# A change to a kernel

A Trainium2 kernel in Tile. Each change is traced through the code before it is run; then its result is given, and at the end why.

## The inputs

From the reference program:

~~~python
D_MODEL = 1024
BATCH = 1
SEQ = 128
DEPTH = 1
DEC_BATCH = 1
DEC_SEQ = 512
PAST_LEN = 128
GRID_W = 64
N_HEADS = 8
HEAD_K = 128
HEAD_V = 128
QK_DIM = N_HEADS * HEAD_K
V_DIM = N_HEADS * HEAD_V
QKV_DIM = 2 * QK_DIM + V_DIM
CHUNK = 64
SHORT_CONV = 5
CONV_DIM = 512
CONV_WIDTH = 31
FF_DIM = ((8 * D_MODEL // 3 + 255) // 256) * 256
IN_DIM = QKV_DIM + V_DIM + 4 * N_HEADS + 2 * CONV_DIM + 2 * D_MODEL
SPLITS = (QKV_DIM, QKV_DIM + V_DIM, QKV_DIM + V_DIM + 4 * N_HEADS,
          QKV_DIM + V_DIM + 4 * N_HEADS + 2 * CONV_DIM)
EPS = 1e-6
kernel_name = "hybrid_deltanet_conformer_diffusion_step"
_first_inputs = setup_inputs
_narrow_inputs = setup_inputs
~~~

The reference program's inputs, by name, type and shape:

~~~text
x_prompt: float32 [1, 128, 1024]
x_sample: float32 [1, 512, 1024]
state_delta: float32 [1, 1, 2, 8, 128, 128]
c: float32 [1, 1024]
c_ctx: float32 [1024]
w_ada: float32 [1, 1024, 6144]
b_ada: float32 [1, 6144]
norm1: float32 [1, 1024]
w_in: float32 [1, 1024, 7200]
conv_qkv: float32 [1, 5, 3072]
a_log: float32 [1, 2, 8]
dt_bias: float32 [1, 2, 8]
norm_o: float32 [1, 128]
w_a_out: float32 [1, 1024, 1024]
conv_dw: float32 [1, 31, 512]
b_dw: float32 [1, 512]
ln_g: float32 [1, 512]
ln_b: float32 [1, 512]
w_b_out: float32 [1, 512, 1024]
w_o: float32 [1, 1024, 1024]
norm2: float32 [1, 1024]
w_gu: float32 [1, 1024, 5632]
w_down: float32 [1, 2816, 1024]
norm_f: float32 [1024]
~~~

## The kernel

This version passes the check below. Parts that the changes do not touch are left out, as marked.

~~~python
import math
from contextlib import ExitStack
from itertools import chain
import concourse.bass as bass
from concourse import mybir
from concourse.masks import make_identity
from concourse._compat import with_exitstack
F32 = mybir.dt.float32
F32R = mybir.dt.float32r
F16 = mybir.dt.float16
I32 = mybir.dt.int32
AF = mybir.ActivationFunctionType
ALU = mybir.AluOpType
PSUM = bass.MemoryType.PSUM
DRAM = bass.MemoryType.DRAM
P = 128
D = 1024
NK = D // P
H = 8
NCH = 5
COLS = 644
HALF = 322
OFF = [0, 130, 258, 386, 514]
SPANS = [(0, 128), (130, 512)]
FF = 2816
NF = FF // P
CW = 31
EPS = 1e-6
NEG = -1.0e30
C_Z, C_AB, C_GLU, C_GATE = 3072, 4096, 4128, 5152
GRP = ((0, 4), (4, 1))
CONV_RATE = 5
PRI_A, PRI_B = 800, 400
def chain_late(make):
    yield from make()
@with_exitstack
def hybrid_step(ctx, tc, I, O, dbg=None):
    nc = tc.nc
    es = ctx.enter_context
    V, S_, G, PE = nc.vector, nc.scalar, nc.gpsimd, nc.tensor
    sb = es(tc.tile_pool(name="sb", bufs=1))
    dr = es(tc.tile_pool(name="dr", bufs=1, space=DRAM))
    ps = es(tc.tile_pool(name="ps", bufs=4, space=PSUM))
    BUFS = {"wr": 2, "wl": 2, "wh": 2, "sub": 3, "H": 4, "K": 4, "Q": 3, "C": 4, "F": 2, "dd": 4, "v2": 3, "S": 2, "y32": 2}
    SIZE = {"wr": 1024, "wl": 1024, "wh": 1024, "sub": 1024, "H": 4 * COLS, "K": 4 * COLS,
            "Q": 4 * COLS, "C": 2 + COLS, "F": COLS, "dd": 256, "v2": 512, "S": 512, "y32": 512}
    def T_(tag, name, dt=F32, cols=None):
        return sb.tile([P, cols or SIZE[tag]], dt, tag=tag, name=name, bufs=BUFS[tag])
    def const(name, shape, dt=F32):
        return sb.tile(list(shape), dt, name=name, bufs=1)
    def mm_ps():
        return ps.tile([P, 512], F32, tag="mm", name="mm")
    def sm_ps(dt=F32):
        return ps.tile([P, 512], dt, tag="sm", name="sm")
    def g3(ap, a):
        return ap.rearrange("p (a b) -> p a b", a=a)
    def bc(ap, shape):
        return ap.to_broadcast(shape)
    def dump(name, ap):
        if dbg is not None and name in dbg:
            nc.sync.dma_start(out=dbg[name], in_=ap.bitcast(F32) if ap.dtype == F32R else ap)
    def split(hi, lo, x, lo_eng=None):
        S_.activation(hi, x, AF.Copy)
        (lo_eng or V).tensor_tensor(out=lo, in0=x, in1=hi.bitcast(F32), op=ALU.subtract)
    def order(ins, before):
        tc.add_manual_dep(ins.ins, before.ins.name,
                          mybir.DependencyInfo(mybir.DependencyClass.NoSync, mybir.DependencyReason.DATA),
                          reason="order")
    def load_w(src, lo_eng=None, after=None):
        a, b = src.shape[1], src.shape[2]
        n = a * b
        wr = T_("wr", "wr")
        ld = nc.sync.dma_start(out=g3(wr[:, :n], a), in_=src)
        if after is not None:
            order(ld, after)
        wh = T_("wh", "wh", F32R)
        wl = T_("wl", "wl", F32R)
        split(wh[:, :n], wl[:, :n], wr[:, :n], lo_eng or G)
        return g3(wh[:, :n], a), g3(wl[:, :n], a)
    def cols_of(w, c0, n=P):
        return w[:, c0:c0 + n].rearrange("(k p) c -> p k c", p=P)
    def proj(w, xh, xl, nk):
        pp = (mm_ps(), mm_ps())
        wh, wl = w
        for kt in range(nk):
            for j, (a, b) in enumerate(((wh, xh), (wh, xl), (wl, xh))):
                for hf in range(2):
                    PE.matmul(pp[hf][:, :HALF], a[:, kt, :],
                              b[kt // 4][:, kt % 4, hf * HALF:(hf + 1) * HALF],
                              start=(kt == 0 and j == 0), stop=(kt == nk - 1 and j == 2))
        return pp
    def halves(pp, ap):
        for hf in range(2):
            yield pp[hf][:, :HALF], ap[:, hf * HALF:(hf + 1) * HALF]
    def rms_scale(out, ss, n):
        V.tensor_scalar(out=out, in0=ss, scalar1=1.0 / n, scalar2=EPS, op0=ALU.mult, op1=ALU.add)
        G.tensor_tensor(out=out, in0=out, in1=bc(mhalf, list(out.shape)), op=ALU.pow)
    x_rows = [I["x_prompt"][0]] + [I["x_sample"][0, 128 * i:128 * i + 128] for i in range(4)]
    w_in, w_ada = I["w_in"][0], I["w_ada"][0]
    wao, wbo, wo, wgu, wd = (I[k][0] for k in ("w_a_out", "w_b_out", "w_o", "w_gu", "w_down"))
    def load_x(n):
        t = T_("Q", f"x{n}")
        x3 = g3(t[:, :2560], NCH)
        c = slice(512 * n, 512 * n + 512)
        nc.sync.dma_start(out=x3[:, 0, :], in_=I["x_prompt"][0][:, c])
        nc.sync.dma_start(out=x3[:, 1:, :], in_=I["x_sample"][0][:, c].rearrange("(i p) c -> p i c", p=P))
        return x3
    rows = T_("dd", "rows")[:, :P]
    G.memset(rows, 0.0)
    for k, (nm, n) in enumerate((("c_ctx", 8), ("c", 8), ("norm1", 8), ("norm2", 8))):
        src = I[nm] if nm == "c_ctx" else I[nm][0]
        nc.sync.dma_start(out=rows[8 * k:8 * k + 8, :], in_=src.rearrange("(a b) -> a b", b=P))
    xs = [load_x(0), load_x(1)]
# ... lines 114 to 129 left out
    gdr = dr.tile([2, 2, D], F32, name="gdr")
    gcd = dr.tile([2, H, NCH, P], F32, name="gcd")
    ogd = dr.tile([H, P, COLS], F32, name="ogd")
    zd = dr.tile([H, P, COLS], F32, name="zd")
    tgd = dr.tile([2 * NK, P, COLS], F32, name="tgd")
    ucd = dr.tile([4, P, COLS], F32, name="ucd")
    atd = dr.tile([2, 2, NCH, P, 2, P], F32, name="atd")
# ... lines 137 to 159 left out
    for n in range(2):
        for i in range(NCH):
# ... lines 162 to 167 left out
            if i % 2 == 0:
                S_.activation(dst, g3(pt, 4), AF.Copy)
            else:
                V.tensor_copy(dst, g3(pt, 4))
    for pr in range(4):
        ws = []
        for j in range(2):
            w = T_("K" if j == 0 else "Q", f"wada{pr}{j}")[:, :2048].rearrange("p (k c) -> p k c", k=NK)
            nc.sync.dma_start(out=w, in_=cols_of(w_ada, 1024 * j + 256 * pr, 256))
            ws.append(w)
# ... lines 178 to 233 left out
    NY = NCH * 32
# ... lines 235 to 241 left out
    def exact_exp(out, x, tmp):
        n = x.shape[1]
        k, r, u = (tmp[:, j * n:(j + 1) * n] for j in range(3))
        ki = tmp[:, 3 * n:4 * n].bitcast(I32)
        V.tensor_scalar(out=r, in0=x, scalar1=-87.0, scalar2=87.0, op0=ALU.max, op1=ALU.min)
        V.tensor_scalar(out=k, in0=r, scalar1=1.4426950408889634, scalar2=12582912.0, op0=ALU.mult, op1=ALU.add)
        V.tensor_scalar(out=k, in0=k, scalar1=12582912.0, scalar2=None, op0=ALU.subtract)
# ... lines 249 to 255 left out
    for c0, cn in GRP:
# ... lines 257 to 261 left out
        V.tensor_scalar(out=y[:, c0:c0 + cn, 1, :], in0=pt[:, :cn, 32:48], scalar1=-1.0, scalar2=None, op0=ALU.mult)
    V.scalar_tensor_tensor(out=ex[:, :NY], in0=yf, scalar=-1.0, in1=yf, op0=ALU.mult, op1=ALU.min)
    etmp = T_("sub", "etmp")
    exact_exp(ex, ex, etmp)
# ... lines 266 to 271 left out
    NT = 8
# ... lines 273 to 279 left out
    NG = 2 * H * NCH
    def v4(ap):
        return ap.rearrange("p (d h c) -> p d h c", d=2, h=H)
# ... lines 283 to 293 left out
    for d in range(2):
        sg = 1 if d == 0 else -1
        a, b = (0, -1) if d == 0 else (0, -1)
        G.affine_select(out=tri[:, 0, d, :], in_=tri[:, 0, d, :], pattern=[[sg, P]], compare_op=ALU.is_ge,
                        fill=0.0, base=0, channel_multiplier=-sg)
        G.affine_select(out=tri[:, 1, d, :], in_=tri[:, 1, d, :], pattern=[[-sg, P]], compare_op=ALU.is_gt,
                        fill=0.0, base=0, channel_multiplier=sg)
        G.affine_select(out=tri[:, 2, d, :], in_=tri[:, 2, d, :], pattern=[[0, P]], compare_op=ALU.is_ge,
                        fill=0.0, base=(63 if d == 0 else -64), channel_multiplier=-sg)
        G.affine_select(out=maskadd[:, d, :], in_=maskadd[:, d, :], pattern=[[sg, P]], compare_op=ALU.is_ge,
                        fill=NEG, base=0, channel_multiplier=-sg)
        o4 = off16[:, d, :].rearrange("p (b r) -> p b r", b=4)
        G.affine_select(out=o4, in_=o4, pattern=[[32 * sg, 4], [0, 32]], compare_op=ALU.is_gt, fill=0.0,
                        base=(0 if d == 0 else -31), channel_multiplier=-sg)
    V.tensor_tensor(out=tri[:, 2], in0=tri[:, 0], in1=tri[:, 2], op=ALU.subtract)
    dec = const("dec", [P, 3, NG])
# ... lines 310 to 312 left out
    for d in range(2):
        r = slice(40 * d, 40 * d + 40)
        for k in range(3):
            PE.matmul(pg[:, 80 * k + 40 * d:80 * k + 40 * d + 40], tri[:, k, d, :], g[:, r], start=True, stop=True)
    ones = T_("dd", "ones")[:, :P]
    G.memset(ones, 1.0)
    PE.matmul(pg[:, 240:320], ones, g, start=True, stop=True)
    V.tensor_copy(gc, pg[:, 160:240])
    V.tensor_tensor(out=bcol, in0=lb, in1=gc, op=ALU.subtract)
# ... lines 322 to 336 left out
    NX = 3
    L16 = [const(f"L16{i}", [P, 4, P], F16) for i in range(6)]
    XA = [const(f"XA{i}", [P, 4, P], F16) for i in range(NX)]
    XB = [const(f"XB{i}", [P, 4, P], F16) for i in range(NX)]
    for t in XA + XB:
        G.memset(t, 0.0)
    def proj_in(col, after=None):
        return proj(load_w(cols_of(w_in, col), after=after), hh, hl, NK)
    def conv_silu(pp, ct, out):
# ... lines 346 to 356 left out
        S_.activation(ci[:, :n], acc[:, :n], AF.Tanh, scale=0.5)
        out = acc if out is None else out
        V.scalar_tensor_tensor(out=out[:, :n], in0=ci[:, :n], scalar=1.0, in1=acc[:, :n], op0=ALU.add, op1=ALU.mult)
        return out
    def t_chunks(src, fn):
        for c0, cn in GRP:
            pt = g3(sm_ps(), 4)
            for c in range(cn):
                PE.transpose(pt[:, c, :], src(c0 + c), ident)
            fn(c0, cn, pt[:, :cn, :])
    sj = const("sj", [P, P], F16)
    class Head:
        pass
    def head_qkv(h, T):
        kt_ = T_("K", "K")
        k3 = kt_.rearrange("p (a b) -> p a b", a=4)
        T.q2 = k3[:, 0, :]
        T.kT, T.ktok, T.vtok = (k3[:, j, :640].rearrange("p (c i) -> p c i", c=NCH) for j in (1, 2, 3))
        ssq = sb.tile([P, 2, NCH], F32, tag="ssq", name="ssq", bufs=4)
        T.rn = rn = sb.tile([P, 2, NCH], F32, tag="rn", name="rn", bufs=4)
        got = G.memset(k3[:, 3, 640:], 0.0)
        def take(j, keep):
            def fn(c0, cn, pt):
                for c in range(cn):
                    S_.activation(sj, pt[:, c, :], AF.Square, accum_out=ssq[:, j, c0 + c:c0 + c + 1])
                if keep is not None:
                    S_.activation(keep[:, c0:c0 + cn, :], pt, AF.Copy)
            return fn
        def norm(j):
            V.tensor_scalar(out=rn[:, j], in0=ssq[:, j], scalar1=4 * EPS, scalar2=None, op0=ALU.add)
            G.tensor_tensor(out=rn[:, j], in0=rn[:, j], in1=bc(mhalf, [P, NCH]), op=ALU.pow)
        k2 = conv_silu(proj_in(1024 + 128 * h, got), 8 + h, None)
        flush()
        yield 7.0
        pp = proj_in(128 * h, got)
        t_chunks(lambda c: k2[:, OFF[c]:OFF[c] + P], take(1, T.ktok))
        norm(1)
        V.tensor_tensor(out=T.ktok, in0=T.ktok, in1=bc(rn[:, 1, :].unsqueeze(2), [P, NCH, P]), op=ALU.mult)
        conv_silu(pp, h, T.q2)
        yield 9.0
        pp = proj_in(2048 + 128 * h, got)
        t_chunks(lambda c: T.q2[:, OFF[c]:OFF[c] + P], take(0, None))
        norm(0)
        t_chunks(lambda c: T.ktok[:, c, :],
                 lambda c0, cn, pt: S_.activation(T.kT[:, c0:c0 + cn, :], pt, AF.Copy))
        v2 = conv_silu(pp, 16 + h, None)
        late.append(lambda: t_chunks(
            lambda c: v2[:, OFF[c]:OFF[c] + P],
            lambda c0, cn, pt: S_.activation(T.vtok[:, c0:c0 + cn, :], pt, AF.Copy, scale=0.5)))
        yield 9.0
    late = []
    def flush():
        while late:
            late.pop(0)()
    def v5(t):
        return t[:, :2560].rearrange("p (d h c i) -> p d h c i", d=2, h=2, c=NCH)
    def pair_prep(p, TT, R):
# ... lines 414 to 416 left out
        for j_ in range(2):
            h = 2 * p + j_
            T = TT[j_]
# ... lines 420 to 427 left out
            for c0 in range(0, NCH, 2):
                pt = g3(sm_ps(), 4)
                cc = range(c0, min(c0 + 2, NCH))
                for c in cc:
                    j = 2 * (c - c0)
                    PE.matmul(pt[:, j, :], T.kT[:, c, :], T.kT[:, c, :], start=True, stop=True)
                    PE.matmul(pt[:, j + 1, :], T.kT[:, c, :], T.q2[:, OFF[c]:OFF[c] + P], start=True, stop=True)
                for c in cc:
                    j = 2 * (c - c0)
# ... lines 437 to 440 left out
            for d in range(2):
                v = Bn[:, d, j_]
                G.affine_select(out=v, in_=v, pattern=[[0, NCH], [1, P]], compare_op=ALU.not_equal, fill=-1.0,
                                base=0, channel_multiplier=-1)
            yield 12.0
        Cc = T_("sub", "Cc").rearrange("p (n c) -> p n c", n=32)
        G.memset(Cc[:, 20:, :], 0.0)
# ... lines 448 to 451 left out
        M = T_("sub", "M").rearrange("p (n c) -> p n c", n=32)
        V.transpose(out=M, in_=Cc.rearrange("p n c -> p c n"))
        Xf = T_("sub", "X")
        X = Xf.rearrange("p (n c) -> p n c", n=32)
        G.affine_select(out=X, in_=M, pattern=[[1, 32], [-1, 32]], compare_op=ALU.is_gt, fill=0.0, base=0,
                        channel_multiplier=0)
        tmp = sb.tile([P, 256], F32, tag="stmp", name="stmp", bufs=1)
# ... lines 459 to 465 left out
        T1 = T_("sub", "T1").rearrange("p (n c) -> p n c", n=32)
        T2 = T_("sub", "T2").rearrange("p (n c) -> p n c", n=32)
        V.transpose(out=T1, in_=X.rearrange("p r c -> p c r"))
        V.transpose(out=T2, in_=X)
        yield 25.0
        Bd = Bt[:, :2560].rearrange("p (d n i) -> p d n i", d=2, n=10)
        def invert(k, lane):
# ... lines 473 to 475 left out
            if k < 4:
# ... lines 477 to 480 left out
                def v(t):
                    return t
            else:
                parts = ((0, 2, 0, 8), (2, 2, 1, 8))
                B4, off = Bd[:, :, 8:10, :], off16.unsqueeze(2)
                shape = [P, 2, 2, P]
                def v(t):
                    return t.rearrange("p (a b) i -> p a b i", a=2)
            blocks = [B4[:, j, :] if k < 4 else B4[:, j // 2, j % 2, :] for j in range(4)]
            G.tensor_tensor(out=v(ct), in0=B4, in1=bc(off, shape), op=ALU.mult)
            for o, cnt, d, n0 in parts:
                n0 += 10 * d
                for b in range(4):
                    r = slice(32 * b, 32 * b + 32)
                    for dst, src in ((xa, T1 if d == 0 else T2), (xb, T2 if d == 0 else T1)):
                        S_.activation(dst[r, o:o + cnt, 32 * b:32 * b + 32],
                                      src[r, :, n0:n0 + cnt].rearrange("p o n -> p n o"), AF.Copy)
            yield
            def mm4(lhs, rhs):
                pt = g3(sm_ps(), 4)
                for j in range(4):
                    PE.matmul(pt[:, j, :], lhs[j], rhs[:, j, :], start=True, stop=True)
                return pt
            def l4(t):
                return [t[:, j, :] for j in range(4)]
            S_.activation(a, mm4(l4(ct), xa), AF.Copy)
            S_.activation(atr, mm4(l4(xa), ct), AF.Copy)
            yield
            V.tensor_tensor(out=zt, in0=mm4(l4(a), xb), in1=xb, op=ALU.add)
            S_.activation(a2, mm4(l4(atr), a), AF.Copy)
            yield
            V.tensor_tensor(out=yt, in0=mm4(l4(a2), zt), in1=zt, op=ALU.add)
            yield
            ptr = g3(sm_ps(F16), 4)
            for j in range(4):
                PE.transpose(ptr[:, j, :], yt[:, j, :], ident16)
            y32 = g3(T_("y32", "y32"), 4)
            S_.activation(y32, ptr, AF.Copy)
            yield
            V.tensor_tensor(out=rr, in0=mm4(blocks, y32), in1=bc(ident.unsqueeze(1), [P, 4, P]), op=ALU.add)
            yield
            V.tensor_tensor(out=B4, in0=v(mm4(l4(rr), yt)), in1=v(yt), op=ALU.add)
            yield
        lanes = [chain(*(invert(k, lane) for k in range(lane, 5, NX))) for lane in range(NX)]
        while lanes:
            for ln in list(lanes):
                if next(ln, 0) == 0:
                    lanes.remove(ln)
                else:
                    yield 1.5
        R.Y1 = Bn
    def pair_scan(p, TT, R):
        Y1 = R.Y1
        R.oacc = oacc = sb.tile([P, 2, NCH, P], F32, tag="oacc", name="oacc", bufs=1)
        S = None
        seen = set()
        DJ = [(d, j) for d in range(2) for j in range(2)]
        def q4(ap):
            return ap.rearrange("p (d j i) -> p d j i", d=2, j=2)
        for step in range(NCH):
            ck = (0, 0) if step == 0 else (step, NCH - step)
            first = step == 0
            at = q4(aux_at[step % 2])
            for d in range(2):
                nc.sync.dma_start(out=at[:, d], in_=atd[p % 2, d, ck[d]])
            if step == 1:
                S = q4(T_("S", "S"))
                for d in range(2):
                    nc.sync.dma_start(out=S[:, d], in_=I["state_delta"][0, 0, d, 2 * p:2 * p + 2]
                                      .rearrange("h k v -> k h v"))
            if not first:
                r = q4(T_("v2", "r"))
                pr = q4(sm_ps())
                for d, j in DJ:
                    PE.matmul(pr[:, d, j, :], TT[j].kT[:, ck[d], :], S[:, d, j, :], start=True, stop=True)
                for d, j in DJ:
                    c, h = ck[d], 2 * p + j
                    V.scalar_tensor_tensor(out=r[:, d, j, :], in0=pr[:, d, j, :], scalar=neg_eg[:, d, h, c:c + 1],
                                           in1=TT[j].vtok[:, c, :], op0=ALU.mult, op1=ALU.add)
                pq = q4(sm_ps())
                for d, j in DJ:
                    PE.matmul(pq[:, d, j, :], TT[j].q2[:, OFF[ck[d]]:OFF[ck[d]] + P], S[:, d, j, :],
                              start=True, stop=True)
                for d, j in DJ:
                    c, h = ck[d], 2 * p + j
                    if (j, c) not in seen:
                        seen.add((j, c))
                        S_.activation(oacc[:, j, c, :], pq[:, d, j, :], AF.Copy, scale=eg[:, d, h, c:c + 1])
                    else:
                        V.scalar_tensor_tensor(out=oacc[:, j, c, :], in0=pq[:, d, j, :], scalar=eg[:, d, h, c:c + 1],
                                               in1=oacc[:, j, c, :], op0=ALU.mult, op1=ALU.add)
            pv = q4(sm_ps())
            for d, j in DJ:
                rhs = TT[j].vtok[:, ck[d], :] if first else r[:, d, j, :]
                PE.matmul(pv[:, d, j, :], Y1[:, d, j, ck[d], :], rhs, start=True, stop=True)
            vn = q4(T_("v2", "vn"))
            S_.activation(vn, pv, AF.Copy)
            if step != NCH - 1:
                vw = q4(T_("v2", "vw"))
                for d in range(2):
                    V.tensor_tensor(out=vw[:, d], in0=pv[:, d],
                                    in1=bc(wk[:, d, 2 * p:2 * p + 2, ck[d]:ck[d] + 1], [P, 2, P]), op=ALU.mult)
                pS = q4(sm_ps())
                for d, j in DJ:
                    PE.matmul(pS[:, d, j, :], TT[j].ktok[:, ck[d], :], vw[:, d, j, :], start=True, stop=True)
                Sn = q4(T_("S", "Sn"))
                if first:
                    S_.activation(Sn, pS, AF.Copy)
                    for d in range(2):
                        nc.sync.dma_start(out=O["new_state_delta"][0, 0, d, 2 * p:2 * p + 2]
                                          .rearrange("h k v -> k h v"), in_=Sn[:, d])
                else:
                    for d, j in DJ:
                        V.scalar_tensor_tensor(out=Sn[:, d, j, :], in0=S[:, d, j, :],
                                               scalar=egl[:, d, 2 * p + j, ck[d]:ck[d] + 1], in1=pS[:, d, j, :],
                                               op0=ALU.mult, op1=ALU.add)
                    S = Sn
            po = q4(sm_ps())
            for d, j in DJ:
                PE.matmul(po[:, d, j, :], at[:, d, j, :], vn[:, d, j, :], start=True, stop=True)
            for d in range(2):
                o = oacc[:, :, ck[d], :]
                if first and d == 0:
                    S_.activation(o, po[:, d], AF.Copy)
                else:
                    V.tensor_tensor(out=o, in0=po[:, d], in1=o, op=ALU.add)
            yield 10.0
    def pair_out(p, TT, R):
        oacc = R.oacc
        so = sb.tile([P, 3, 2, NCH], F32, tag="so", name="so", bufs=2)
        sso, cq, fo = so[:, 0], so[:, 1], so[:, 2]
        for j in range(2):
            for c in range(NCH):
                S_.activation(sj, oacc[:, j, c, :], AF.Square, accum_out=sso[:, j, c:c + 1])
            V.tensor_scalar(out=cq[:, j, :], in0=TT[j].rn[:, 0, :], scalar1=128.0 ** -0.5, scalar2=None, op0=ALU.mult)
        V.tensor_tensor(out=fo, in0=cq, in1=cq, op=ALU.mult)
        V.tensor_tensor(out=fo, in0=fo, in1=sso, op=ALU.mult)
        V.tensor_scalar(out=fo, in0=fo, scalar1=1.0 / 128, scalar2=EPS, op0=ALU.mult, op1=ALU.add)
        G.tensor_tensor(out=fo, in0=fo, in1=bc(mhalf.unsqueeze(2), [P, 2, NCH]), op=ALU.pow)
        V.tensor_tensor(out=fo, in0=fo, in1=cq, op=ALU.mult)
        for j in range(2):
            V.tensor_tensor(out=oacc[:, j], in0=oacc[:, j], in1=bc(fo[:, j].unsqueeze(2), [P, NCH, P]), op=ALU.mult)
        yield 3.0
        for j in range(2):
            t = T_("C", "onT")
            G.memset(t[:, 128:130], 0.0)
            G.memset(t[:, 642:644], 0.0)
            pl = sm_ps()
            for c in range(1, NCH):
                PE.transpose(pl[:, 128 * c - 128:128 * c], oacc[:, j, c, :], ident)
            S_.activation(t[:, 130:642], pl, AF.Copy, scale=vC[:, 72:73])
            pl = sm_ps()
            PE.transpose(pl[:, :P], oacc[:, j, 0, :], ident)
            S_.activation(t[:, 0:128], pl[:, :P], AF.Copy, scale=vC[:, 72:73])
            nc.sync.dma_start(out=ogd[2 * p + j], in_=t[:, :COLS])
            yield 4.0
    def tap(k, t4):
        return vB[:, 4 * k + t4:4 * k + t4 + 1]
    def glu(t4):
        u = T_("F", "u")
        tu = T_("C", "tu")[:, :COLS]
        for s, d in halves(proj_in(C_GLU + 512 + 128 * t4), tu):
            S_.activation(d, s, AF.Tanh, scale=0.5)
        yield 7.0
        for hf, (s, d) in enumerate(halves(proj_in(C_GLU + 128 * t4), u)):
            V.scalar_tensor_tensor(out=d, in0=tu[:, hf * HALF:(hf + 1) * HALF], scalar=1.0, in1=s,
                                   op0=ALU.add, op1=ALU.mult)
        conv_q.append(glu_conv(t4, u))
        yield 7.0
    def glu_conv(t4, u):
        acc = T_("F", "uacc")
        V.tensor_scalar(out=acc, in0=u, scalar1=tap(15, t4), scalar2=vB[:, 124 + t4:125 + t4],
                        op0=ALU.mult, op1=ALU.add)
        ug = u[:, 130:642].rearrange("p (r w) -> p r w", w=64)
        ag = acc[:, 130:642].rearrange("p (r w) -> p r w", w=64)
        for k in range(CW):
            dl = k - 15
            if dl == 0:
                continue
            a0, a1 = max(0, -dl), max(0, dl)
            V.scalar_tensor_tensor(out=acc[:, a0:128 - a1], in0=u[:, a0 + dl:128 - a1 + dl], scalar=tap(k, t4),
                                   in1=acc[:, a0:128 - a1], op0=ALU.mult, op1=ALU.add)
            if t4 < 2:
                V.scalar_tensor_tensor(out=ag[:, :, a0:64 - a1], in0=ug[:, :, a0 + dl:64 - a1 + dl],
                                       scalar=tap(k, t4), in1=ag[:, :, a0:64 - a1], op0=ALU.mult, op1=ALU.add)
            elif abs(dl) < 8:
                lo, hi = 130 + 64 * a0, 642 - 64 * a1
                V.scalar_tensor_tensor(out=acc[:, lo:hi], in0=u[:, lo + 64 * dl:hi + 64 * dl], scalar=tap(k, t4),
                                       in1=acc[:, lo:hi], op0=ALU.mult, op1=ALU.add)
            yield
        nc.sync.dma_start(out=ucd[t4], in_=acc)
    conv_q = []
    def conv_some(n):
        while n > 0 and conv_q:
            if next(conv_q[0], 0) is None:
                n -= 1
            else:
                conv_q.pop(0)
    def gate_z(h):
        pz = proj_in(C_Z + 128 * h)
        t = T_("C", "tz")[:, :COLS]
        for s, d in halves(pz, t):
            S_.activation(d, s, AF.Tanh, scale=0.5)
        for s, d in halves(pz, t):
            V.scalar_tensor_tensor(out=d, in0=d, scalar=1.0, in1=s, op0=ALU.add, op1=ALU.mult)
        nc.sync.dma_start(out=zd[h], in_=t)
        yield 7.0
    def gate_m(m):
        t = T_("C", "tgt")[:, :COLS]
        for s, d in halves(proj_in(C_GATE + 128 * m), t):
            S_.activation(d, s, AF.Tanh, scale=0.5)
        nc.sync.dma_start(out=tgd[m], in_=t)
        yield 7.0
    def ada_round(r):
        pa = sm_ps()
        for kt in range(NK):
            for hf in range(2):
                w = T_("sub", "wada")
                c0 = 2048 * r + 1024 * hf
                nc.sync.dma_start(out=w, in_=w_ada[128 * kt:128 * kt + 128, c0:c0 + 1024])
                for g in range(2):
                    gg = 2 * hf + g
                    PE.matmul(pa[32 * gg:32 * gg + 32, :], sc[:, kt, :], w[:, 512 * g:512 * g + 512],
                              start=(kt == 0), stop=(kt == NK - 1), tile_position=(0, 32 * gg))
            if kt % 2 == 1:
                yield 4.0
        br = T_("C", "br")[:, :512]
        for g in range(4):
            c0 = 2048 * r + 512 * g
            nc.sync.dma_start(out=br[32 * g:32 * g + 32, :], in_=I["b_ada"][0, c0:c0 + 512].partition_broadcast(32))
        V.tensor_tensor(out=br, in0=pa, in1=br, op=ALU.add)
        pt = g3(sm_ps(), 4)
        for cc in range(4):
            PE.transpose(pt[:, cc, :], br[:, 128 * cc:128 * cc + 128], ident)
        for q in range(2):
            if r == 1:
                V.tensor_copy(mod2B[:, 4 * q:4 * q + 4, :], pt[:, :, 64 + 32 * q:66 + 32 * q])
                nc.sync.dma_start(out=gdr[0, :, 512 * q:512 * q + 512], in_=br[32 * q:32 * q + 2, :])
            else:
                V.scalar_tensor_tensor(out=mod2A[:, 4 * q:4 * q + 4, :], in0=pt[:, :, 32 * q:32 * q + 2], scalar=1.0,
                                       in1=bc(vC[:, 24 + 4 * q:28 + 4 * q].unsqueeze(2), [P, 4, 2]),
                                       op0=ALU.add, op1=ALU.mult)
                nc.sync.dma_start(out=gdr[1, :, 512 * q:512 * q + 512], in_=br[64 + 32 * q:66 + 32 * q, :])
        yield 4.0
    aux = T_("Q", "aux")
    aux_at = [aux[:, 512 * k:512 * k + 512] for k in range(2)]
    L16 += [aux[:, 1024 + 256 * k:1280 + 256 * k].bitcast(F16).rearrange("p (a b) -> p a b", a=4) for k in range(6)]
    TT = [Head() for _ in range(H)]
    for h in range(2):
        for _ in head_qkv(h, TT[h]):
            pass
    flush()
    FILL = [[gate_z(h) for h in range(5)],
            [gate_z(5), gate_z(6), gate_z(7), gate_m(0), gate_m(1)],
            [glu(0), glu(1), gate_m(2)],
            [glu(2), glu(3)] + [gate_m(m) for m in range(3, 9)],
            [ada_round(1)] + [gate_m(m) for m in range(9, 16)]]
    def with_priority(gen, off):
        while True:
            with tc.high_priority(offset=off):
                w = next(gen, None)
            if w is None:
                return
            yield w
    def weave(*streams):
        live = list(streams)
        while live:
            st = min(live, key=lambda t: t[1])
            w = next(st[0], None)
            if w is None:
                live.remove(st)
                continue
            st[1] += w
            if st[2]:
                flush()
                conv_some(CONV_RATE)
    Rs = [Head() for _ in range(4)]
    for p in range(-1, 4):
        A, B, M = [], [], [*FILL[p + 1]]
        if p >= 0:
            T2 = TT[2 * p:2 * p + 2]
            A = [with_priority(chain(pair_scan(p, T2, Rs[p]), chain_late(lambda: pair_out(p, T2, Rs[p]))), PRI_A)]
        if p < 3:
            B = [with_priority(pair_prep(p + 1, TT[2 * p + 2:2 * p + 4], Rs[p + 1]), PRI_B)]
        heads = [head_qkv(2 * p + 4 + j, TT[2 * p + 4 + j]) for j in range(2)] if p < 2 else []
        stA, stB = [chain(*A), 0.0, False], [chain(*B), 0.0, False]
        def late_heads():
            for w in stA[0]:
                pass
            for hd in heads:
                yield from hd
            flush()
        weave(stA, stB, [chain(*M, late_heads()), 0.0, True])
    conv_some(1000)
    uc = g3(T_("Q", "uc"), 4)
    for t4 in range(4):
        nc.sync.dma_start(out=uc[:, t4, :], in_=ucd[t4])
    for i in range(NCH):
        pt = sm_ps()
        for t4 in range(4):
            PE.transpose(pt[:, 128 * t4:128 * t4 + 128], uc[:, t4, OFF[i]:OFF[i] + P], ident)
        st = sb.tile([P, 10], F32, tag="st", name="st", bufs=2)
        V.bn_stats(out=st[:, 0:6], in_=pt)
        V.bn_aggr(out=st[:, 6:8], in_=st[:, 0:6])
        V.tensor_scalar(out=st[:, 8:9], in0=st[:, 7:8], scalar1=EPS, scalar2=None, op0=ALU.add)
        G.tensor_tensor(out=st[:, 8:9], in0=st[:, 8:9], in1=mhalf, op=ALU.pow)
        z = T_("v2", "zn")
        V.tensor_scalar(out=z, in0=pt, scalar1=st[:, 6:7], scalar2=st[:, 8:9], op0=ALU.subtract, op1=ALU.mult)
        p2 = sm_ps()
        for t4 in range(4):
            PE.transpose(p2[:, 128 * t4:128 * t4 + 128], z[:, 128 * t4:128 * t4 + 128], ident)
        for t4 in range(4):
            S_.activation(uc[:, t4, OFF[i]:OFF[i] + P], p2[:, 128 * t4:128 * t4 + 128], AF.Identity,
                          scale=vC[:, 64 + t4:65 + t4], bias=vC[:, 68 + t4:69 + t4])
    G.memset(uc[:, :, 128:130], 0.0)
    G.memset(uc[:, :, 642:644], 0.0)
    sh = [g3(T_("Q", "sh", F32R), 4)]
    sl = [g3(T_("Q", "sl", F32R), 4)]
    for t4 in range(4):
        t = T_("F", "tsw")
        S_.activation(t, uc[:, t4, :], AF.Tanh)
        V.scalar_tensor_tensor(out=t, in0=t, scalar=1.0, in1=uc[:, t4, :], op0=ALU.add, op1=ALU.mult)
        split(sh[0][:, t4, :], sl[0][:, t4, :], t)
    dump("sconv", sh[0])
    oh = [g3(T_("K", f"oh{q}", F32R), 4) for q in range(2)]
    ol = [g3(T_("K", f"ol{q}", F32R), 4) for q in range(2)]
    for h in range(H):
        t = T_("C", "zin")[:, :COLS]
        nc.sync.dma_start(out=t, in_=zd[h])
        on = T_("C", "on")[:, :COLS]
        nc.sync.dma_start(out=on, in_=ogd[h])
        V.tensor_tensor(out=on, in0=on, in1=t, op=ALU.mult)
        split(oh[h // 4][:, h % 4, :], ol[h // 4][:, h % 4, :], on)
    adas = ada_round(2)
    mh = [g3(T_("H", f"mh{q}", F32R), 4) for q in range(2)]
    ml = [g3(T_("H", f"ml{q}", F32R), 4) for q in range(2)]
    for m in range(NK):
        ta, tb = T_("C", "ta")[:, :COLS], T_("F", "tb")
        nc.sync.dma_start(out=ta, in_=tgd[m])
        nc.sync.dma_start(out=tb, in_=tgd[NK + m])
        for t, y in ((ta, proj(load_w(cols_of(wao, 128 * m)), oh, ol, NK)),
                     (tb, proj(load_w(cols_of(wbo, 128 * m)), sh, sl, 4))):
            for s, d in halves(y, t):
                V.scalar_tensor_tensor(out=d, in0=d, scalar=1.0, in1=s, op0=ALU.add, op1=ALU.mult)
        V.tensor_tensor(out=ta, in0=ta, in1=tb, op=ALU.add)
        split(mh[m // 4][:, m % 4, :], ml[m // 4][:, m % 4, :], ta)
        next(adas, 0)
    for _ in adas:
        pass
    for q in range(2):
        dump(f"m{q}", mh[q])
    x1 = [load_x(0), load_x(1)]
    g1b = T_("Q", "g1b")[:, :2 * D].rearrange("p (r c) -> p r c", r=2)
    for r in range(2):
        nc.sync.dma_start(out=g1b[:, r, :], in_=gdr[0, r].partition_broadcast(P))
    V.tensor_scalar(out=g1b, in0=g1b, scalar1=0.5, scalar2=None, op0=ALU.mult)
    h2h = [g3(T_("K", f"h2h{q}", F32R), 4) for q in range(2)]
    h2l = [g3(T_("K", f"h2l{q}", F32R), 4) for q in range(2)]
    for t in h2h + h2l:
        G.memset(t[:, :, 128:130].bitcast(F32), 0.0)
        G.memset(t[:, :, 642:644].bitcast(F32), 0.0)
    def acc_ps():
        return [sm_ps() if i < 4 else mm_ps() for i in range(NCH)]
    def tok_proj(w, row0, nk, n, xh, xl, done, tail, lo_eng=None):
        acc = acc_ps()
        ng = (nk + 1) // 2
        ws = {}
        def mms(i, q):
            c = slice(OFF[i], OFF[i] + P)
            wh, wl = ws[q]
            for k2 in range(wh.shape[1]):
                kt = 2 * q + k2
                for j, (a, b) in enumerate(((xh, wh), (xh, wl), (xl, wh))):
                    PE.matmul(acc[i], a[kt // 4][:, kt % 4, c], b[:, k2, :], start=(kt == 0 and j == 0),
                              stop=(kt == nk - 1 and j == 2))
        for q in range(ng):
            r0 = row0 + 256 * q
            r1 = min(r0 + 256, row0 + 128 * nk)
            ws[q] = load_w(w[r0:r1, 512 * n:512 * n + 512].rearrange("(k p) c -> p k c", p=P), lo_eng)
            if q < ng - tail:
                for i in range(NCH):
                    mms(i, q)
        for i in range(NCH):
            for q in range(ng - tail, ng):
                mms(i, q)
            done(i, acc[i])
    def residual(gb_, n, i, pt):
        t = T_("C", "tr")[:, :512]
        xv = x1[n][:, i, :]
        V.tensor_tensor(out=t, in0=pt, in1=gb_[:, 0 if i == 0 else 1, 512 * n:512 * n + 512], op=ALU.mult)
        V.tensor_tensor(out=xv, in0=xv, in1=t, op=ALU.add)
        return t, xv
    def sumsq(t, xv, n, i):
        S_.activation(t, xv, AF.Square, accum_out=ss[:, i, n:n + 1])
        if n == 1:
            s = s1[:, i:i + 1]
            V.tensor_tensor(out=s, in0=ss[:, i, 0:1], in1=ss[:, i, 1:2], op=ALU.add)
            rms_scale(s, s, D)
    def after_wo(n):
        def done(i, pt):
            t, xv = residual(g1b, n, i, pt)
            sumsq(t, xv, n, i)
            if n == 0:
                return
            r = 0 if i == 0 else 1
            c = slice(OFF[i], OFF[i] + P)
            for q in range(2):
                xn = T_("v2", "xn")
                V.tensor_scalar(out=xn, in0=x1[q][:, i, :], scalar1=s1[:, i:i + 1], scalar2=None, op0=ALU.mult)
                pt2 = mm_ps()
                for k in range(4):
                    PE.transpose(pt2[:, 128 * k:128 * k + 128], xn[:, 128 * k:128 * k + 128], ident)
                hf = T_("S", "hf")
                for k in range(4):
                    kk = 4 * q + k
                    src, dst = pt2[:, 128 * k:128 * k + 128], hf[:, 128 * k:128 * k + 128]
                    if k % 2 == 0:
                        V.tensor_scalar(out=dst, in0=src, scalar1=mod2A[:, kk, r:r + 1],
                                        scalar2=mod2B[:, kk, r:r + 1], op0=ALU.mult, op1=ALU.add)
                    else:
                        S_.activation(dst, src, AF.Identity, scale=mod2A[:, kk, r:r + 1],
                                      bias=mod2B[:, kk, r:r + 1])
                split(h2h[q][:, :, c], h2l[q][:, :, c], g3(hf, 4))
        return done
    for n in range(2):
        tok_proj(wo, 0, NK, n, mh, ml, after_wo(n), 2)
    for q in range(2):
        dump(f"h2{q}", h2h[q])
    g2b = T_("Q", "g2b")[:, :2 * D].rearrange("p (r c) -> p r c", r=2)
    for r in range(2):
        nc.sync.dma_start(out=g2b[:, r, :], in_=gdr[1, r].partition_broadcast(P))
    nfb = T_("sub", "nfb")
    nc.sync.dma_start(out=nfb, in_=I["norm_f"].partition_broadcast(P))
    def after_down(n, last):
        def done(i, pt):
            t, xv = residual(g2b, n, i, pt)
            if not last:
                return
            sumsq(t, xv, n, i)
            if n == 1:
                y = T_("sub", "yo")
                for q in range(2):
                    V.scalar_tensor_tensor(out=y[:, 512 * q:512 * q + 512], in0=x1[q][:, i, :],
                                           scalar=s1[:, i:i + 1], in1=nfb[:, 512 * q:512 * q + 512],
                                           op0=ALU.mult, op1=ALU.mult)
                dst = O["y_prompt"][0] if i == 0 else O["y_sample"][0, 128 * i - 128:128 * i]
                nc.sync.dma_start(out=dst, in_=y)
        return done
    f0 = 0
    for part, nf in enumerate((8, 8, 6)):
        fh = [g3(T_("H", f"fh{q}", F32R), 4) for q in range(2)]
        fl = [g3(T_("H", f"fl{q}", F32R), 4) for q in range(2)]
        for f in range(nf):
            pgt, pup = (proj(load_w(cols_of(wgu, FF * j + 128 * (f0 + f))), h2h, h2l, NK) for j in range(2))
            t = T_("C", "ft")[:, :COLS]
            for s, d in halves(pgt, t):
                S_.activation(d, s, AF.Silu)
            for s, d in halves(pup, t):
                V.tensor_tensor(out=d, in0=d, in1=s, op=ALU.mult)
            split(fh[f // 4][:, f % 4, :], fl[f // 4][:, f % 4, :], t)
        for n in range(2):
            tok_proj(wd, 128 * f0, nf, n, fh, fl, after_down(n, part == 2), 1, V)
        f0 += nf
_INS = ["x_prompt", "x_sample", "state_delta", "c", "c_ctx", "w_ada", "b_ada", "norm1", "w_in",
        "conv_qkv", "a_log", "dt_bias", "norm_o", "w_a_out", "conv_dw", "b_dw", "ln_g", "ln_b",
        "w_b_out", "w_o", "norm2", "w_gu", "w_down", "norm_f"]
_OUTS = {"y_prompt": (1, 128, 1024), "y_sample": (1, 512, 1024),
         "new_state_delta": (1, 1, 2, 8, 128, 128)}
def kernel(**inputs):
    import numpy as np
    import concourse.bacc as bacc
    import concourse.tile as tile
    from concourse.bass_utils import run_bass_kernel_spmd
    nc = bacc.Bacc("TRN2", target_bir_lowering=False, num_devices=1)
    arrays, ins, outs = {}, {}, {}
    for name in _INS:
        a = np.ascontiguousarray(inputs[name])
        arrays["in_" + name] = a
        ins[name] = nc.dram_tensor("in_" + name, a.shape, mybir.dt.from_np(a.dtype), kind="ExternalInput").ap()
    for name, shape in _OUTS.items():
        outs[name] = nc.dram_tensor("out_" + name, shape, F32, kind="ExternalOutput").ap()
    with tile.TileContext(nc, schedule_with_timeline_sim=True) as tc:
        hybrid_step(tc, ins, outs)
    r = run_bass_kernel_spmd(nc, [arrays], core_ids=[0])
    return tuple(r.results[0]["out_" + name] for name in _OUTS)
~~~

## The check

Each version is built for the chip and then run in the instruction-level simulator with its race detector on. The run must end, and the outputs must be finite and agree with the reference within bounds. A version can fail by a data race, a semaphore race, a deadlock, NaN or inf, wrong values, a read of memory that it has not written, or a refusal by the build. The simulator fills memory that was never written with NaN and refuses most reads of bytes that still belong to an earlier tile. Tile gives a tile its slot at its first write; tiles of one tag take their slots in the order in which the code first writes them, while other ready work may be reordered; a deadlock over slots is found when the kernel is built.

## Change 1, to the kernel above

~~~diff
--- before.py
+++ after.py
@@ -637,6 +637,7 @@
     def tap(k, t4):
         return vB[:, 4 * k + t4:4 * k + t4 + 1]
     def glu(t4):
+        conv_some(1000)
         u = T_("F", "u")
         tu = T_("C", "tu")[:, :COLS]
         for s, d in halves(proj_in(C_GLU + 512 + 128 * t4), tu):
@@ -726,15 +727,11 @@
     aux_at = [aux[:, 512 * k:512 * k + 512] for k in range(2)]
     L16 += [aux[:, 1024 + 256 * k:1280 + 256 * k].bitcast(F16).rearrange("p (a b) -> p a b", a=4) for k in range(6)]
     TT = [Head() for _ in range(H)]
-    for h in range(2):
-        for _ in head_qkv(h, TT[h]):
-            pass
-    flush()
-    FILL = [[gate_z(h) for h in range(5)],
-            [gate_z(5), gate_z(6), gate_z(7), gate_m(0), gate_m(1)],
-            [glu(0), glu(1), gate_m(2)],
-            [glu(2), glu(3)] + [gate_m(m) for m in range(3, 9)],
-            [ada_round(1)] + [gate_m(m) for m in range(9, 16)]]
+    Rs = [Head() for _ in range(4)]
+    gates = [gate_z(h) for h in range(H)] + [gate_m(m) for m in range(16)]
+    fill = [*gates[:6], glu(0), *gates[6:10], glu(1), *gates[10:14], glu(2), *gates[14:18], glu(3), *gates[18:]]
+    fill = chain(*fill)
+    done = set()
     def with_priority(gen, off):
         while True:
             with tc.high_priority(offset=off):
@@ -742,35 +739,47 @@
             if w is None:
                 return
             yield w
-    def weave(*streams):
-        live = list(streams)
-        while live:
-            st = min(live, key=lambda t: t[1])
-            w = next(st[0], None)
-            if w is None:
-                live.remove(st)
-                continue
+    def scans():
+        for p in range(4):
+            T2 = TT[2 * p:2 * p + 2]
+            while ("prep", p) not in done:
+                yield 0
+            yield from with_priority(pair_scan(p, T2, Rs[p]), PRI_A)
+            done.add(("scan", p))
+            yield from with_priority(pair_out(p, T2, Rs[p]), PRI_A)
+    def preps():
+        for p in range(4):
+            while ("heads", p) not in done or (p >= 2 and ("scan", p - 2) not in done):
+                yield 0
+            yield from with_priority(pair_prep(p, TT[2 * p:2 * p + 2], Rs[p]), PRI_B)
+            done.add(("prep", p))
+    def mains():
+        for p in range(4):
+            while p >= 2 and ("scan", p - 2) not in done:
+                w = next(fill, None)
+                flush()
+                if w is not None:
+                    conv_some(CONV_RATE)
+                yield w or 0
+            for j in range(2):
+                for w in head_qkv(2 * p + j, TT[2 * p + j]):
+                    conv_some(CONV_RATE)
+                    yield w
+            flush()
+            done.add(("heads", p))
+        for w in fill:
+            conv_some(CONV_RATE)
+            yield w
+    live = [[g(), 0.0] for g in (scans, preps, mains)]
+    while live:
+        st = min(live, key=lambda t: t[1])
+        w = next(st[0], None)
+        if w is None:
+            live.remove(st)
+        elif w > 0:
             st[1] += w
-            if st[2]:
-                flush()
-                conv_some(CONV_RATE)
-    Rs = [Head() for _ in range(4)]
-    for p in range(-1, 4):
-        A, B, M = [], [], [*FILL[p + 1]]
-        if p >= 0:
-            T2 = TT[2 * p:2 * p + 2]
-            A = [with_priority(chain(pair_scan(p, T2, Rs[p]), chain_late(lambda: pair_out(p, T2, Rs[p]))), PRI_A)]
-        if p < 3:
-            B = [with_priority(pair_prep(p + 1, TT[2 * p + 2:2 * p + 4], Rs[p + 1]), PRI_B)]
-        heads = [head_qkv(2 * p + 4 + j, TT[2 * p + 4 + j]) for j in range(2)] if p < 2 else []
-        stA, stB = [chain(*A), 0.0, False], [chain(*B), 0.0, False]
-        def late_heads():
-            for w in stA[0]:
-                pass
-            for hd in heads:
-                yield from hd
-            flush()
-        weave(stA, stB, [chain(*M, late_heads()), 0.0, True])
+        else:
+            st[1] = min(t[1] for t in live if t is not st) + 0.01
     conv_some(1000)
     uc = g3(T_("Q", "uc"), 4)
     for t4 in range(4):
@@ -811,7 +820,7 @@
         nc.sync.dma_start(out=on, in_=ogd[h])
         V.tensor_tensor(out=on, in0=on, in1=t, op=ALU.mult)
         split(oh[h // 4][:, h % 4, :], ol[h // 4][:, h % 4, :], on)
-    adas = ada_round(2)
+    adas = chain(ada_round(1), ada_round(2))
     mh = [g3(T_("H", f"mh{q}", F32R), 4) for q in range(2)]
     ml = [g3(T_("H", f"ml{q}", F32R), 4) for q in range(2)]
     for m in range(NK):
@@ -824,6 +833,7 @@
                 V.scalar_tensor_tensor(out=d, in0=d, scalar=1.0, in1=s, op0=ALU.add, op1=ALU.mult)
         V.tensor_tensor(out=ta, in0=ta, in1=tb, op=ALU.add)
         split(mh[m // 4][:, m % 4, :], ml[m // 4][:, m % 4, :], ta)
+        next(adas, 0)
         next(adas, 0)
     for _ in adas:
         pass
~~~

### Trace

**Step 1, the diff in order.**
- `glu`: `conv_some(1000)` is added before `u = T_("F", "u")`; this touches tag F and `ucd`.
- The initial two-head loop and `FILL` are removed. `gates`, one chained `fill` and the set `done` replace them.
- `weave` and the round loop are removed. Generators `scans`, `preps`, `mains` and a scheduling loop replace them. Tags K, Q, C, `rn`, `ssq`, `oacc`, the DRAM tile `atd` and the constants behind `invert` get a new trace order.
- `adas` becomes `chain(ada_round(1), ada_round(2))`, advanced twice per `m`. This touches tags sub, C and sm, plus `mod2B` and `gdr[0]`.
- No tile shape, buffer count or pool size changes.

**Step 2, does the new loop end, and can `min` get an empty sequence?** A yield of 0 computes `min(t[1] for t in live if t is not st)`, which fails if `st` is alone. `scans` yields 0 only while a prep is missing, and then `preps` is live. `preps` yields 0 only while heads or a scan are missing, and then `mains` or `scans` is live. `mains` yields 0 only with `("scan", p - 2)` missing, and then `scans` is live. The wait chain is heads 0, prep 0, scan 0, heads 2, with no cycle. `with_priority` passes 12.0, 25.0, 1.5, 10.0, 3.0 and 4.0, all positive. Two idle streams step each other up by 0.01 until they pass the working one. The loop ends.

**Step 3, is K reused too early?** Tag K has 4 slots. Heads 0 to 3 fill them. Head 4's first K write is `G.memset(k3[:, 3, 640:], 0.0)`, and `mains` reaches it only after `("scan", 0)` is in `done`. The K readers of pair 0 are `pair_prep(0)` and `pair_scan(0)`, both fully traced by then; `pair_out` reads only `rn` and `oacc`. Heads 6 and 7 wait for scan 1 likewise. The release of each old tile depends only on earlier-traced instructions.

**Step 4, is `rn` reused too early?** `rn` has 4 slots, and head 4 writes its `rn` in `norm(1)`. `pair_out(0)` reads `TT[j].rn[:, 0, :]`, yet `done.add(("scan", p))` stands before `pair_out`. The old code ran `for w in stA[0]: pass` before the heads. Tracing the resume: the last `pair_scan` yield returns, the next call ends it, adds to `done`, and goes straight into `yield from with_priority(pair_out(...))`. Only `yield 3.0` returns control, after both `rn` reads. `mains` cannot run between. The read of head 0's `rn` is thus traced before head 4 exists; the line `yield 3.0`, placed after the reads, closes this.

**Step 5, Bn, `atd`, `oacc` and `aux`.** The lines that allocate `Bn` and `Bt` in `pair_prep` are left out. `preps` demands `("scan", p - 2) in done`, so at most pairs p and p-1 are live, as when the old rounds ran scan p beside prep p+1. `atd[p % 2]` is read by scan p-2 before prep p is traced. Preps stay serial among themselves, so XA, XB and L16 have one user. `oacc` has one slot, and scan p+1 follows `pair_out(p)` in one generator. S, `vn`, `vw` and `r` belong to `scans` alone.

**Step 6, can `late` be missed?** Head h appends a lambda over `v2` in tag C. The next head flushes after its first `conv_silu`, and `mains` flushes after two heads before `done.add(("heads", p))`. So `vtok` is written before prep or scan traces a read. Between `v2` and its flush, C may get two `onT` tiles and the next head's tiles. `conv_silu` is partly left out; `acc` and `ci` are visible. The `v2` transposes need an sm slot and write `vtok`, whose slot is already held; they depend on no later C tile. They can run first and free `v2`. No cycle.

**Step 7, could heads start with a glu half traced?** `glu` holds `tu` (C) over `yield 7.0`. If heads came in between, `tu` would stay live while its reader waits behind the heads' `wr` loads. Counting from the visible yields: heads 0 to 3 bring `mains` to 100. Prep 0 runs from about 50 over 24 + 25 + 35·1.5 = 101.5, to about 151.5. Scan 0 ends near 201.5. `mains` takes six gates (142), glu 0 (156), four gates (184), glu 1 (198), one gate (205), then heads 4 and 5 to 255. Scan 1 runs from about 253 to 303; three gates (276), glu 2 (290) and two gates (304) precede heads 6 and 7. No glu is cut. The count rests on partly hidden code; even if one were cut, `tu` takes one of four C slots from a free pool. The other long-lived tile, `v2` or `k2`, frees by itself, leaving two for `acc` and `ci`.

**Step 8, tag F.** `conv_some(1000)` finishes the previous `glu_conv`, whose last act is the DMA to `ucd[t4]`. Then `u` and later `uacc` take the two F slots. Glu 3 is drained by later calls and by the retained `conv_some(1000)` before `uc` reads `ucd`.

**Step 9, `fill` completeness.** Slices 0:6, 6:10, 10:14, 14:18 and 18: cover all 24 gates, and the four glus stand between. The final `for w in fill` exhausts them. `zd`, `tgd` and `ucd` are complete before their reads, and `ogd` is written by `scans` before the loop ends.

**Step 10, `ada_round(1)` moved.** Each round yields 4 + 1 times, so ten yields in all against sixteen `next` calls, with the final drain behind them. `mod2B` is first read in `after_wo`, and `gdr[0]` at `g1b`, both after `for _ in adas`. The rounds are serial: one `pa` in sm is held while `proj` uses mm, so the sm slots suffice. `wada` in tag sub is traced after all prep tiles. `sc` is also read by round 2 at this same place, so it is still alive. The four column writes of `pa` lie in separate 32-partition quadrants, and the Trainium skill (PSUM page) makes the zero region per bank and quadrant, so the `start` flags do not clear one another. `br` reads `pa` only after the last stops.

**Step 11, names.** The local functions `done` in `after_wo` and `after_down` shadow the set only inside those functions, after its last use. `chain_late` is merely unused.

**Step 12, forecast.** No failing place was found. The riskiest access is `pair_out(p)` reading `rn` after `("scan", p)` is announced. It is closed because the same resume traces it up to `yield 3.0`. The remaining doubt is slot pressure in C under the new interleaving. A pass is expected.

Verdict before the run: it passes the check (chance of passing: 86 in 100).

### Result

The version passed the check.

## Why change 1 passed

A near version deadlocked:

~~~text
DeadlockException: Deadlock detected!
Tile uacc_4876 (needed by I-4877, InstTensorScalarPtr from kernel.py::652) is waiting for a slot of tag 'F' of pool 'sb' (bufs=2); all of that tag's slots are held by u_3483, u_4637.
Tile wada_8206 (needed by I-8207, InstDMACopy from kernel.py::700) is waiting for a slot of tag 'sub' of pool 'sb' (bufs=3); all of that tag's slots are held by wada_8194, wada_8198, wada_8202.
Tile h2h0_9056 (needed by I-9060, InstMemset from kernel.py::849) is waiting for a slot of tag 'K' of pool 'sb' (bufs=4); all of that tag's slots are held by oh0_8030, oh1_8031, ol0_8032, ol1_8033.
[cut]
~~~

From that version to this one:

~~~diff
--- before.py
+++ after.py
@@ -638,4 +638,5 @@
         return vB[:, 4 * k + t4:4 * k + t4 + 1]
     def glu(t4):
+        conv_some(1000)
         u = T_("F", "u")
         tu = T_("C", "tu")[:, :COLS]
@@ -728,6 +729,6 @@
     TT = [Head() for _ in range(H)]
     Rs = [Head() for _ in range(4)]
-    fill = [gate_z(h) for h in range(H)] + [gate_m(m) for m in range(2)] + [glu(t4) for t4 in range(4)]
-    fill += [gate_m(m) for m in range(2, 16)]
+    gates = [gate_z(h) for h in range(H)] + [gate_m(m) for m in range(16)]
+    fill = [*gates[:6], glu(0), *gates[6:10], glu(1), *gates[10:14], glu(2), *gates[14:18], glu(3), *gates[18:]]
     fill = chain(*fill)
     done = set()
~~~

The place most likely to break is tag `F`, which has two slots for `u` and `uacc`. A `u` stays held until its own `glu_conv` has read it, and that generator writes `uacc` only at its first `next`. Two `u` tiles must therefore never be written before the older one's `uacc`.

`conv_some(1000)`, first in `glu`, runs every queued `glu_conv` through its `ucd` DMA. First writes in tag `F` then go `u`, `uacc`, `u`, `uacc`.

The near version lacks that line and puts the four glus back to back. A conv yields 30 times, and `CONV_RATE` is 5 per yield of `mains`, so its yields take six calls; its DMA and the next conv's `uacc` come in a seventh. With no heads between, only four calls come between appending conv 0 and writing the third `u`. That is 20 yields, so the second `uacc` is not yet written. Heads can shift which glu is hit. The message shows this state: `uacc_4876` waits while `u_3483, u_4637` hold both slots. Which glus these are is not pinned. The `wada` and `h2h0` waits are likely downstream.

Spacing by four gates alone gives five calls, 25 of 30 yields, so a conv can still be unfinished when the next glu starts. Spacing without the drain was not run. The rule comes from the build's slot rule, the code and the message.

On a chip. No chip run of this version is shown, and a pass in the simulator leaves that open.

The trace in hindsight. Step 8 decided it: the drain finishes the previous conv before the next `u`. It did not count the 30 yields against five per call, or show what order would deadlock, and step 12 ranked the `rn` read as riskier than tag `F`. Recounted and correct: four heads to 100, prep 101.5, scan 50, 24 gates, ten ada yields against sixteen `next` calls. Steps 5, 6 and 7 rest partly on left-out lines of `pair_prep`, `conv_silu` and `invert`. The result settles the doubt about `C` slots for this build and simulator run.

To carry over. When generators that share a small tag are reordered or put back to back, list the tag's first writes in trace order, and check that no producer tile can fill the last slot before an older one's deferred consumer has obtained its own.
